# A change to a kernel

A Trainium2 kernel in raw Bass. Each change is traced through the code before it is run; then its result is given, and at the end why.

## The inputs

From the reference program:

~~~python
D_MODEL = 1024
BATCH = 1
SEQ = 512
DEPTH = 2
D_CONV = D_MODEL
CONV_WIDTH = 3
RET_HEADS = 4
RET_QK_DIM = 128
RET_V_DIM = 256
RET_QK = RET_HEADS * RET_QK_DIM
RET_V = RET_HEADS * RET_V_DIM
CHUNK = 128
ROPE_BASE = 10000.0
D_FF = 4 * D_MODEL
EPS = 1e-6
MAX_START = 1024
IN_SIZES = (D_CONV, D_CONV, D_CONV, RET_QK, RET_QK, RET_V, RET_V, D_MODEL, D_MODEL)
D_IN = 3 * D_CONV + 2 * RET_QK + 2 * RET_V + 2 * D_MODEL
DEPTH_2 = 1
GRID_W = 64
CTX_LEN = 256
N_MIXERS = 2
N_MOD = 6
NORM_EPS = 1e-6
NA_HEADS = 16
NA_HEAD_DIM = D_MODEL // NA_HEADS
NA_WIN_H = 8
NA_WIN_W = 16
HY_FILTER_WIDTH = 64
HY_EMB_DIM = 33
HY_BANDS = (HY_EMB_DIM - 1) // 2
HY_SHORT_WIDTH = 3
HY_DECAY_TARGET = 1e-2
HY_SHORT_DECAY_PCT = 0.3
HY_LONG_DECAY_PCT = 1.5
D_FF_2 = 2816
FFN_CONV_WIDTH = 3
_drawn_inputs = setup_inputs
def setup_inputs(seed=0):
    out = dict(first_inputs(seed))
    for name, value in second_inputs(seed + 1).items():
        if name != "x":
            out[name + "_2"] = value
    return out
def setup_inputs(seed=0):
    import zlib
    import numpy as np
    out = dict(_drawn_inputs(seed))
    spreads = {}
    factors = {'ret_norm': 6.576,
     'norm_final': 2.727,
     'l0_norm1_2': 7.842,
     'l0_na_q_gain_2': 8.0,
     'l0_na_k_gain_2': 8.0,
     'l0_na_rpb_2': 8.0,
     'l0_ffn_conv_b_2': 31.567,
     'l0_norm2_2': 8.0}
    for name, (base, spread) in spreads.items():
        noise = np.random.default_rng([zlib.crc32(name.encode()), seed]).standard_normal(out[name].shape)
        drawn = base * np.exp(spread * noise) if base else spread * noise
        out[name] = __import__('jax').numpy.asarray(drawn.astype(out[name].dtype))
    for name, factor in factors.items():
        out[name] = (out[name] * factor).astype(out[name].dtype)
    return out
~~~

## The kernel

This version passes the check below. Parts that the changes do not touch are left out, as marked.

~~~python
from contextlib import ExitStack
import numpy as np
import concourse.bass as bass
from concourse import mybir
F32 = mybir.dt.float32
F32R = mybir.dt.float32r
I32 = mybir.dt.int32
ACT = mybir.ActivationFunctionType
ALU = mybir.AluOpType
AX_X = mybir.AxisListType.X
P = 128
D = 1024
DT = D // P
S = 512
DEPTH = 2
# ... lines 16 to 18 left out
LOW_COLS = 2 * P
# ... lines 20 to 22 left out
FF = 4 * D
FF_GROUPS = FF // D
V_WIDE = 512
# ... lines 26 to 40 left out
JOB_FF = JOB_O + O_JOBS
FF_GROUP_JOBS = 2 * DT
LAYER_JOBS = JOB_FF + FF_GROUPS * FF_GROUP_JOBS
# ... lines 44 to 50 left out
TILE_FF = TILE_H2 + DT
LAYER_TILES = TILE_FF + FF_GROUPS * DT
# ... lines 53 to 58 left out
MOD_GROUP = MOD_LAYER // FF_GROUPS
MOD_CTX = 2 * DT // FF_GROUPS
MOD_REST = MOD_GROUP - MOD_CTX
MOD_ORDER = [t for g in range(FF_GROUPS) for t in
             [g * MOD_CTX + s for s in range(MOD_CTX)] + [2 * DT + g * MOD_REST + s for s in range(MOD_REST)]]
MOD_ORDER += range(2 * DT + FF_GROUPS * MOD_REST, MOD_TILES)
CTX = 256
GRID_W, GRID_H = 64, S // 64
NH, HD = 16, 64
WIN = 16
# ... lines 69 to 79 left out
HEAD_KEYS = S + CTX
# ... lines 81 to 90 left out
FAST = ((0, 1), (0, 2), (0, 3), (1, 1), (1, 2))
FAST_JOBS = {L * LAYER_JOBS + JOB_FF + g * FF_GROUP_JOBS + 2 * j: (L, g, j)
             for L, g in FAST for j in range(DT // 2)}
PAIR_OF = {n: i for i, n in enumerate(sorted(FAST_JOBS))}
HALF_T = S // 2
HALF_K = DT // 2
T1, T2, T3, T4 = range(4)
PIECES = ("A11", "S3", "S2", "S4", "A12", "S1", "A22")
PLACE = {"A11": 0, "S3": 1, "S2": 2, "S4": 3, "A12": 4, "S1": 6, "A22": 7}
# ... lines 100 to 139 left out
def build(nc, x, ctx_in, weights, mod_weights, params, positions, decay, key_mask, rpb, block_ones, ident, out):
# ... lines 141 to 144 left out
    with ctx:
        sem = lambda name: ctx.enter_context(nc.semaphore(name))
        KB = 1024
        base = -(-nc.sbuf_base // 64) * 64
        def at(name, offset, shape, dt=F32):
# ... lines 150 to 155 left out
        A_hi, A_lo, Af, Alf = pair("A", 48 * KB)
# ... lines 157 to 174 left out
        root_of = lambda h: Alf[:, RH + h, :]
# ... lines 176 to 179 left out
        set_hi = at("set_hi", 160 * KB, [2 * RING, V_WIDE], F32R)
        set_lo = at("set_lo", 176 * KB, [2 * RING, V_WIDE], F32R)
        set_lo_f = at("set_lo_f", 176 * KB, [2 * RING, V_WIDE])
# ... lines 183 to 236 left out
        stat = at("stat", 204 * KB + 4 * PARAMS + 512 + 8 * MOD_TILES + 256, [12])
        MIN, SUM, INV, IDLE = 0, 2, 4, 6
        CTX_BANK, SUM_BANK, SCORE_BANKS, TURN_BANK, OUT_BANK = 2, 3, (4, 5), 6, 7
        ps = ctx.enter_context(nc.psum_tensor("ps", [P, 8, 512], F32))
        NORM_BANK, MOD_BANK, TOKEN_BANK = 4, 5, 6
        mod_turns = ps[:, MOD_BANK:MOD_BANK + 3, :].rearrange("p b (s n) -> p (b s) n", n=P)
        RET_BANKS, VAR_BANK = (4, 5, 1), 0
        O_BANKS = (2, 6)
# ... lines 245 to 250 stand in the diff
        w_lo_ready = sem("w_lo_ready")
        jobs_done = sem("jobs_done")
        bank_free = sem("bank_free")
        tiles_ready = sem("tiles_ready")
        ev_ready = sem("ev_ready")
        ss_ready = sem("ss_ready")
        ms_ready = sem("ms_ready")
        rt_ready = sem("rt_ready")
# ... lines 259 to 306 left out
        mod_reduced = sem("mod_reduced")
# ... lines 308 to 336 left out
        piece_summed = {piece: sem(f"{piece}_summed") for piece in ("S1", "S2", "S3", "S4")}
        piece_high = {piece: sem(f"{piece}_high") for piece in PIECES if piece != "A22"}
        piece_low = {piece: sem(f"{piece}_low") for piece in PIECES if piece != "A22"}
        piece_used = {piece: sem(f"{piece}_used") for piece in PIECES if piece != "S4"}
        first_copied = sem("first_copied")
        second_kept = sem("second_kept")
        third_kept = sem("third_kept")
        c22_added = sem("c22_added")
        c21_added = sem("c21_added")
        diff_ready = sem("diff_ready")
        diff_scaled = sem("diff_scaled")
        t_whole = sem("t_whole")
# ... lines 349 to 354 stand in the diff
        def vector(which, m=0, who=0):
            if who:
                return mod_ctx[:, (which * DT + m) * 2:(which * DT + m) * 2 + 1]
            at_tile = MOD_ORDER.index(which * DT + m)
            return mod[:, at_tile * 2:at_tile * 2 + 1]
        def all_of(which, who=0):
            if who:
                return mod_ctx[:, 2 * which * DT:2 * (which + 1) * DT].rearrange(
# ... lines 363 to 366 left out
            first = MOD_ORDER.index(which * DT)
            return mod[:, 2 * first:2 * (first + DT)].rearrange("p (g s w) -> p g s w", s=MOD_CTX, w=2)[:, :, :, 0]
        def by_tile(ap, first, count, offset=0):
            return ap[:, offset + 2 * first:offset + 2 * (first + count)].rearrange("p (s w) -> p s w", w=2)[:, :, 0]
# ... lines 371 to 382 left out
        def job_of(T, kind):
            return ATT_JOB + 3 * T + ("k", "q", "v").index(kind)
        def ctx_values(T):
            return ps[:, CTX_BANK, CTX:2 * CTX] if T else ps[:, OUT_BANK, 0:CTX]
        def ctx_sums(T):
            return ps[:, CTX_BANK, CTX:2 * CTX] if T else ps[:, SUM_BANK, 0:CTX]
        def place(piece, pair):
            return PLACE[piece] + (2 * (pair % 2) if piece == "S4" else 0)
# ... lines 391 to 396 stand in the diff
            j, i = FAST_JOBS[n][2], PAIR_OF[n]
            if j == 0:
                engine.wait_ge(jobs_done, n + place(piece, i) // 2 + 1)
            elif piece == "S4":
                engine.wait_ge(jobs_done, n + 2)
            else:
                engine.wait_ge(piece_used[piece], i)
        def head_bias(head, kind):
# ... lines 405 to 410 left out
        def _(sp):
# ... lines 412 to 421 left out
            def load_rounds(first, last):
                with sp.Fori(first, last) as i:
# ... lines 424 to 426 left out
            def load(n):
                before = n - RING
                if before - before % 2 in PAIR_OF:
                    if before % 2 == 0:
                        sp.wait_ge(w_lo_ready, before + 2)
                        sp.wait_ge(piece_summed["S1"], PAIR_OF[before] + 1)
# ... lines 433 to 437 left out
            for L, g in FAST:
# ... lines 439 to 471 left out
        def _(pool):
            def low(n, q, hi=None, lo=None, first=False):
                if hi is None:
                    hi, lo = w_hi[:, q, :], w_lo[:, q, :]
                pool.wait_ge(w_hi_ready, n + 1)
                for c in range(V_WIDE if first else 0, BLK, LOW_COLS):
                    last = nc.gpsimd.tensor_tensor(lo[:, c:c + LOW_COLS], w_raw[:, q, c:c + LOW_COLS],
                                                   hi[:, c:c + LOW_COLS].bitcast(F32), ALU.subtract)
                last.then_inc(w_lo_ready, 1)
            def low_rounds(first, last):
                with pool.Fori(first, last) as i:
                    for q in range(RING):
                        low(i * RING + q, q)
            def piece_lows(piece, n):
                i = PAIR_OF[n]
                s = place(piece, i)
                whole = raw_of(piece, n) if piece[0] == "A" else set_lo_f[:, s, :]
                if piece == "S2":
                    pool.wait_ge(piece_summed["S4"], i + 1)
                if piece == "A22":
                    pool.wait_ge(w_hi_ready, n + 2)
                else:
                    pool.wait_ge(piece_high[piece], i + 1)
                for c in range(0, V_WIDE, LOW_COLS):
                    last = nc.gpsimd.tensor_tensor(set_lo[:, s, c:c + LOW_COLS], whole[:, c:c + LOW_COLS],
                                                   set_hi[:, s, c:c + LOW_COLS].bitcast(F32), ALU.subtract)
                if piece == "A22":
# ... lines 499 to 504 stand in the diff
                core = L * LAYER_JOBS + JOB_G + EARLY_G + RING - 1
                low_rounds(L * LAYER_JOBS // RING + (L == 0), core // RING)
                for n in range(core // RING * RING, core):
                    low(n, n % RING)
                for h in range(RH):
                    pool.wait_ge(o_copied, L * RH + (h + 1))
                    nc.gpsimd.tensor_tensor(Alf[:, h, :], Alf[:, h, :], Alf[:, RH + h, :],
                                            ALU.add).then_inc(squares_added, 1)
# ... lines 513 to 515 left out
                for g in range(FF_GROUPS):
                    n = L * LAYER_JOBS + JOB_FF + g * FF_GROUP_JOBS
                    if (L, g) not in FAST:
                        continue
                    low_rounds(done, n // RING)
                    for piece in ("A11", "S2", "A12", "S4", "A22"):
                        piece_lows(piece, n)
                    for j in range(DT // 2):
                        m = n + 2 * j
                        if j + 1 < DT // 2:
# ... lines 526 to 534 stand in the diff
                if head < 2:
                    pool.wait_ge(bias_cleared, 1)
                pool.wait_ge(toep_loaded[head % 2], (head // 2 + 1) * 16)
                if head >= BIAS_SLOTS:
                    T, a = divmod(head - BIAS_SLOTS, 2)
                    pool.wait_ge(min_ready, 2 * STEPS * T + 2 * (STEPS - 1) + a + 1)
                for kind in range(3):
                    n = REAL_KEYS[kind]
                    o = (head % BIAS_SLOTS) * BIAS_LEN + kind * KEYS + REAL[kind].start
                    t = TOEPLITZ_OFF[kind]
                    last = nc.gpsimd.tensor_tensor(
                        bias[:, o:o + n], mask_sb[:, MASK_OFF[kind]:MASK_OFF[kind] + n],
                        toeplitz[:, head % 2, t:t + n], ALU.subtract)
# ... lines 548 to 565 left out
        def _(pe):
# ... lines 567 to 571 left out
            def job(n, q, hi, lo, tiles, kt=DT, bank=None):
                pe.wait_ge(w_lo_ready, n + 1)
                pe.wait_ge(bank_free, n + 1)
                for k in range(kt):
                    if tiles is not None:
                        pe.wait_ge(tiles_ready, tiles + (k + 1))
                    mm = product(ps[:, q if bank is None else bank, :], (w_hi[:, q, k * P:(k + 1) * P], w_lo[:, q, k * P:(k + 1) * P]),
                                 (hi[:, k, :], lo[:, k, :]), k == 0, k == kt - 1)
                mm.then_inc(jobs_done, 1)
            def jobs(n0, count, hi, lo, tiles, kt=DT):
                with pe.Fori(0, count // RING) as i:
                    for q in range(RING):
                        job(n0 + i * RING + q, q, hi, lo, tiles, kt)
            def quarter(piece, n, dst, B, start=False):
                i = PAIR_OF[n]
                s = place(piece, i)
# ... lines 588 to 591 left out
                for k in range(HALF_K):
                    cols = slice(k * P, (k + 1) * P)
                    mm = product(dst, (set_hi[:, s, cols], set_lo[:, s, cols]), B(k), start and k == 0, k == HALF_K - 1, True)
                if piece == "S4":
# ... lines 596 to 598 left out
            def fast_pair(n, part):
                i, q = PAIR_OF[n], n % RING
# ... lines 601 to 609 left out
                elif part == 7:
                    quarter("S3", n, c21, T(T3), start=True)
                elif part == 6:
                    pe.wait_ge(first_copied, i + 1)
                    quarter("S2", n, c12, T(T2))
                elif part == 2:
                    pe.wait_ge(first_copied, i + 1)
                    quarter("A12", n, c11, B21)
                elif part == 5:
                    pe.wait_ge(second_kept, i + 1)
                    quarter("S1", n, c12, T(T1))
                elif part == 4:
                    pe.wait_ge(third_kept, i + 1)
                    quarter("A22", n, c21, T(T4))
                else:
                    pe.wait_ge(c22_added, i + 1)
                    quarter("S4", n, c12, B22)
            def norm_sum(v, by_token=False):
                pe.wait_ge(ss_ready, v + 1)
                if by_token:
                    if v:
                        pe.wait_ge(mod_reduced, v // 2 * FF_GROUPS)
# ... lines 632 to 640 left out
            def first_products():
                pe.wait_ge(h_high, 1)
                pe.wait_ge(first_split, 1)
                for t in range(TOK):
                    nc.tensor.matmul(ps[:, t, :], H_hi[:, 0, t * P:(t + 1) * P], w_hi[:, 0, 0:V_WIDE],
                                     start=True, stop=False)
                pe.wait_ge(tiles_ready, 1)
                for t in range(TOK):
                    nc.tensor.matmul(ps[:, t, :], H_lo[:, 0, t * P:(t + 1) * P], w_hi[:, 0, 0:V_WIDE],
                                     start=False, stop=False)
                pe.wait_ge(first_low, 1)
# ... lines 652 to 665 stand in the diff
                    mm.then_inc(jobs_done, 1)
            def value_jobs(L, n0, tiles):
                pe.wait_ge(bank_free, n0 + RING)
                for i in range(V_JOBS // RING):
                    if i == 1:
                        pe.wait_ge(rt_ready, 2 * L + 1)
                        if L:
                            pe.wait_ge(mod_read, L)
                    for q in range(RING):
# ... lines 675 to 679 left out
                        elif halves:
# ... lines 681 to 683 left out
                        for kk in range(1 if halves and q == 0 else 0, V_TILES):
# ... lines 685 to 687 left out
                            pe.wait_ge(tiles_ready, tiles + (k + 1))
# ... lines 689 to 694 left out
            def attention(L, n):
# ... lines 696 to 698 left out
                def scores(u):
                    h, j = divmod(u, TOK)
                    if j == 0:
                        pe.wait_ge(tiles_ready, L * LAYER_TILES + TILE_QK + 2 * (h + 1))
# ... lines 703 to 705 left out
                    product(ps[:, RET_BANKS[u % 3], 0:S - j * P], (A_hi[:, RH + h, k_tile], A_lo[:, RH + h, k_tile]),
                            (A_hi[:, h, j * P:S], A_lo[:, h, j * P:S]), True, True).then_inc(sc_ready, 1)
# ... lines 708 to 720 left out
                def variance(h):
# ... lines 722 to 724 left out
                    nc.tensor.matmul(ps[:, VAR_BANK, :], ones[:, :], Alf[:, h, :], start=True,
# ... lines 726 to 748 left out
            for L in range(DEPTH):
# ... lines 750 to 764 left out
                            job(n + JOB_MIX + i * RING + q, q, H_hi, H_lo, tiles + TILE_H)
                        else:
                            job(n + JOB_MIX + i * RING + q, q, B_hi, B_lo, tiles + TILE_BZ)
                jobs(n + JOB_O, O_JOBS, A_hi, A_lo, tiles + TILE_MIX)
                for g in range(FF_GROUPS):
                    hi, lo = (C_hi, C_lo) if (L, g) == (DEPTH - 1, FF_GROUPS - 1) else (A_hi, A_lo)
                    ng = n + JOB_FF + g * FF_GROUP_JOBS
                    ready = tiles + TILE_FF + g * DT
# ... lines 773 to 782 stand in the diff
                            fast_pair(m, 6)
                            if j:
                                fast_pair(m - 2, 3)
                            fast_pair(m, 5 if j == DT // 2 - 1 else 2)
# ... lines 787 to 796 stand in the diff
                            job(ng + DT + m, m % RING, hi, lo, None)
                    elif g == 0:
                        job(ng, 0, H_hi, H_lo, tiles + TILE_H2)
                        norm_sum(2 * L + 1)
                        for m in range(1, DT):
                            job(ng + m, m % RING, H_hi, H_lo, tiles + TILE_H2)
                    elif L == DEPTH - 1 and g == FF_GROUPS - 1:
                        for m in range(DT):
                            job(ng + m, m % RING, H_hi, H_lo, tiles + TILE_H2)
# ... lines 806 to 809 left out
                    else:
                        jobs(ng, DT, H_hi, H_lo, tiles + TILE_H2)
                    if (L, g) not in FAST:
                        jobs(ng + DT, DT, hi, lo, ready)
                    pe.wait_ge(mod_summed, L * FF_GROUPS + g + 1)
                    if L == 0 and g == 0:
                        pe.wait_ge(ident_loaded, 16)
                    pe.wait_ge(mod_reduced, L * FF_GROUPS + g)
# ... lines 818 to 827 left out
            def dense(T, kind, first, last):
                n = job_of(T, kind)
                if first == 0:
# ... lines 831 to 837 left out
                for k in range(first, last):
                    if T == 0 and kind == "k":
                        pe.wait_ge(tiles_ready, ATT_TILE + (k + 1))
# ... lines 841 to 844 left out
            def dense_ctx(T, kind):
# ... lines 846 to 853 left out
                elif T:
# ... lines 855 to 861 left out
            def head_sums(T, kind):
# ... lines 863 to 866 left out
                elif kind == "k":
# ... lines 868 to 888 left out
            def scores(g):
# ... lines 890 to 896 left out
                first = (T % 2) * HEAD_KEYS + KEY0[i]
                for a, (l, r) in enumerate(((0, 0), (0, 1), (1, 0))):
                    for head in range(2):
                        rows = slice(HD * head, HD * head + HD)
                        mm = nc.tensor.matmul(
                            ps[:, SCORE_BANKS[head], :], (q_hi, q_lo)[l][rows, T % 2, i * P:(i + 1) * P],
                            (k_hi, k_lo)[r][rows, first:first + 2 * step].rearrange("p (a n) -> p a n", n=step)[:, :, 0:KEYS],
# ... lines 904 to 932 left out
            def output(m, first, last):
                if first == 0:
# ... lines 935 to 941 left out
                for k in range(first, last):
                    pe.wait_ge(o_split, k + 1)
                    mm = product(ps[:, m, :], weight_tiles(WO_JOB + m, k), (B_hi[:, k, :], A_lo[:, k, :]),
# ... lines 945 to 947 left out
            def output_ahead(first, last):
                if first == 0:
                    pe.wait_ge(w_lo_ready, WO_JOB + WO_AHEAD + 1)
                    pe.wait_ge(min_ready, 2 * STEPS * TILES)
                for k in range(first, last):
                    pe.wait_ge(o_split, k + 1)
                    mm = product(ps[:, WO_BANK, :], (wo_hi[:, k * P:(k + 1) * P], wo_lo[:, k * P:(k + 1) * P]),
                                 (B_hi[:, k, :], A_lo[:, k, :]), k == 0, k == DT - 1)
# ... lines 956 to 964 left out
            def pair_job(n, q0, ready, counted, hi, lo):
                pe.wait_ge(w_lo_ready, n + q0 + 2)
                pe.wait_ge(bank_free, n + q0 + 2)
                for k in range(DT):
                    pe.wait_ge(ready, counted + k + 1)
                    for q in range(q0, q0 + 2):
                        mm = product(ps[:, q, :], weight_tiles(n + q, k), (hi[:, k, :], lo[:, k, :]),
# ... lines 972 to 990 left out
            pe.wait_ge(mod_reduced, DEPTH * FF_GROUPS)
# ... lines 992 to 1090 left out
            for k in range(DT):
                mm = product(ps[:, 1, :], (w5_hi[:, k * P:(k + 1) * P], w5_lo[:, k * P:(k + 1) * P]),
                             (B_hi[:, k, :], A_lo[:, k, :]), k == 0, k == DT - 1)
            mm.then_inc(jobs_done, 1)
            for m in range(WO_AHEAD + 2, DT):
                job(WO_JOB + m, m % RING, B_hi, A_lo, None)
            n, tile = FF2_ROUND * RING, ATT_TILE + 2 * DT
            for g, kt in enumerate(FF2_GROUPS):
                hi, lo = ((A_hi, A_lo), (B_hi, B_lo))[g % 2]
                if g == 0:
# ... lines 1101 to 1103 left out
                    pair_job(n, 2, tiles_ready, ATT_TILE + DT, H_hi, H_lo)
# ... lines 1105 to 1107 left out
                jobs(n + 2 * kt, DT, hi, lo, tile, kt)
# ... lines 1109 to 1111 left out
        def _(act):
# ... lines 1113 to 1168 left out
                    ahead(r, q)
            def piece_highs(piece, n):
                i = PAIR_OF[n]
                s = place(piece, i)
                if piece[0] == "A":
                    block = n + (piece[1] == "2")
                    act.wait_ge(w_loaded[block % RING], (block // RING + 1) * 16)
                    free_of(act, piece, n)
# ... lines 1177 to 1183 stand in the diff
                else:
                    high.then_inc(piece_high[piece], 1)
            def copy_first(n):
                q = n % RING
                act.wait_ge(piece_used["A11"], PAIR_OF[n] + 1)
                nc.scalar.activation(ps[:, q + 1, 0:HALF_T], ps[:, q, 0:HALF_T], ACT.Copy).then_inc(first_copied, 1)
            def keep_second(n):
                i = PAIR_OF[n]
                act.wait_ge(piece_used["S2"], i + 1)
# ... lines 1193 to 1195 left out
            def keep_third(n):
                i = PAIR_OF[n]
                act.wait_ge(piece_used["S3"], i + 1)
# ... lines 1199 to 1201 left out
            def squares_of(n, t):
                i, m = PAIR_OF[n], 2 * FAST_JOBS[n][2] + t
                act.wait_ge(bank_free, n + RING + 2 - t)
                nc.scalar.activation(Alf[:, m, :], E[:, t, :], ACT.Square)
                nc.scalar.activation(A_hi[:, m, :], E[:, t, :], ACT.Square).then_inc(e_squared, 1)
            def block_high(n, last_pair=None):
# ... lines 1208 to 1211 left out
                else:
                    act.wait_ge(piece_used["S3"], PAIR_OF[last_pair] + 1)
                nc.scalar.activation(w_hi[:, s, :], w_raw[:, s, :], ACT.Copy).then_inc(w_hi_ready, 1)
            def fast_up(n0):
                for j in range(DT // 2):
                    n = n0 + 2 * j
                    more = j + 1 < DT // 2
                    copy_first(n)
                    if j:
                        piece_highs("S1", n)
                    if more:
                        piece_highs("A11", n + 2)
                    keep_third(n)
                    if more:
                        piece_highs("S3", n + 2)
                    if j:
                        piece_highs("A22", n)
                    if not more:
# ... lines 1230 to 1233 left out
                    if more:
                        piece_highs("S2", n + 2)
                        piece_highs("S4", n + 2)
                    if j:
                        squares_of(n - 2, 0)
                    if more:
                        piece_highs("A12", n + 2)
# ... lines 1241 to 1245 left out
            def down_high(n0, m, L, g):
                if m + 3 < DT:
                    block_high(n0 + m + 3)
                elif (L, g + 1) in FAST:
                    first = n0 + DT
                    for piece in (("A11", "S3"), ("S2", "S4"), ("A12",))[m - 5]:
                        piece_highs(piece, first)
                    if m == DT - 1:
                        piece_highs("S1", first)
                        piece_highs("A22", first)
                else:
                    block_high(n0 + m + 3)
            def scaled_halves(L):
                gain = lambda k: par[:, PAR_NORM2 + L * PAR_LAYER + k:PAR_NORM2 + L * PAR_LAYER + k + 1]
                for k in range(HALF_K):
                    last = nc.scalar.activation(T_lo_f[:, T3, k, :], X[:, k, HALF_T:S], ACT.Copy, scale=gain(k))
                last.then_inc(diff_scaled, 1)
                act.wait_ge(diff_ready, L + 1)
                for k in range(HALF_K):
                    last = nc.scalar.activation(T_lo_f[:, T1, k, :], T_lo_f[:, T1, k, :], ACT.Copy, scale=gain(k))
# ... lines 1266 to 1283 left out
            def first_half(q, half):
                if q == 0 and half == 0:
                    act.wait_ge(first_weights_loaded, 16)
                elif q == 0 or half == 0:
# ... lines 1288 to 1292 left out
            for j in range(X_PARTS):
                part = slice(j * X_PART, (j + 1) * X_PART)
                for m in range(j * X_PART, (j + 1) * X_PART):
                    if m == 0:
                        act.wait_ge(first_tile_loaded, 16)
                    elif m == 1 or m % X_PART == 0:
# ... lines 1299 to 1312 left out
            for L in range(DEPTH):
# ... lines 1314 to 1326 left out
                def turned_high(job):
                    act.wait_ge(qk_turned, L * QK_JOBS + job + 1)
                    nc.scalar.activation(A_hi[:, qk_place(job), :], Alf[:, qk_place(job), :],
# ... lines 1330 to 1349 left out
                for h in range(RH):
                    act.wait_ge(pv_done, L * (RH * TOK) + TOK * (h + 1))
                    for t in range(2):
                        nc.scalar.activation(Clf[:, 2 * h + t, :], ps[:, O_BANKS[h % 2] + t, :], ACT.Copy)
                        sq = nc.scalar.activation(Alf[:, h + RH * t, :], ps[:, O_BANKS[h % 2] + t, :], ACT.Square)
# ... lines 1355 to 1367 left out
                for g in range(FF_GROUPS):
                    rg = r + (JOB_FF + g * FF_GROUP_JOBS) // RING
                    act.wait_ge(mod_used, L * FF_GROUPS + g + 1)
                    act.dma_start(mod_w[:, :, :], mod_weights[L * FF_GROUPS + g]).then_inc(mod_loaded, 16)
                    if (L, g) in FAST:
                        fast_up(rg * RING)
                    elif g == 0:
                        norm_round(rg, 2 * L + 1)
                        scaled_halves(L)
                        for q in range(RING):
                            ahead(rg + 1, q)
                            t_highs(L, (T3, T1, T2, T4)[q])
                    elif L == DEPTH - 1 and g == FF_GROUPS - 1:
# ... lines 1381 to 1397 left out
                    if g < FF_GROUPS - 1:
# ... lines 1399 to 1410 left out
            act.wait_ge(mod_used, DEPTH * FF_GROUPS + 1)
# ... lines 1412 to 1562 left out
        def _(dve):
            fence = dve.drain
            V = nc.vector
            def split(whole, hi, lo, ready=tiles_ready):
                fence()
                V.tensor_copy(hi, whole)
                fence()
                V.tensor_tensor(lo, whole, hi.bitcast(F32), ALU.subtract).then_inc(ready, 1)
# ... lines 1571 to 1581 left out
            def stream_low(v, m, gain):
                dve.wait_ge(h_high, v * DT + (m + 1))
                V.scalar_tensor_tensor(out=H_lo[:, m, :], in0=X[:, m, :], scalar=gain(m), in1=H_hi[:, m, :].bitcast(F32),
                                       op0=ALU.mult, op1=ALU.subtract).then_inc(tiles_ready, 1)
# ... lines 1586 to 1656 left out
            def first_low_half(q):
                dve.wait_ge(first_split, q + 1)
                V.tensor_tensor(w_lo[:, q, 0:V_WIDE], w_raw[:, q, 0:V_WIDE], w_hi[:, q, 0:V_WIDE].bitcast(F32),
                                ALU.subtract).then_inc(first_low, 1)
# ... lines 1661 to 1690 left out
            for L in range(DEPTH):
# ... lines 1692 to 1698 left out
                def value_low(tile):
                    dve.wait_ge(v_high, L * V_JOBS + tile + 1)
                    V.tensor_tensor(V_lo[:, tile % TOK, v_columns(tile)], centered(tile),
                                    V_hi[:, tile % TOK, v_columns(tile)].bitcast(F32),
                                    ALU.subtract).then_inc(tiles_ready, 1)
# ... lines 1704 to 1731 left out
                def turned_low(job):
                    m = qk_place(job)
                    dve.wait_ge(qk_high, L * QK_JOBS + job + 1)
                    V.tensor_tensor(A_lo[:, m, :], Alf[:, m, :], A_hi[:, m, :].bitcast(F32),
                                    ALU.subtract).then_inc(tiles_ready, 1)
                for job in range(QK_JOBS):
# ... lines 1738 to 1746 left out
                    V.tensor_tensor(Alf[:, qk_place(job), :], Cf[:, 0, :], Cf[:, 1, :], ALU.add).then_inc(qk_turned, 1)
# ... lines 1748 to 1816 left out
                with dve.Fori(0, PAIR_JOBS // RING) as i:
                    for q in range(0, RING, 2):
# ... lines 1819 to 1821 left out
                        V.tensor_tensor(Alf[:, i * 2 + q // 2, :], Af[:, q, :], ps[:, q + 1, :],
                                        ALU.mult).then_inc(bank_free, 1)
                with dve.Fori(0, PAIR_JOBS // RING) as i:
                    for q in range(0, RING, 2):
# ... lines 1826 to 1831 left out
                        V.tensor_tensor(Alf[:, m, :], Cf[:, 4, :], Alf[:, m, :], ALU.add)
                        split(Alf[:, m, :], A_hi[:, m, :], A_lo[:, m, :])
# ... lines 1834 to 1845 left out
                def ctx_low(m):
                    dve.wait_ge(hc_high, m + 1)
                    V.scalar_tensor_tensor(out=HC_lo[:, m, :], in0=HC_lo_f[:, m, :], scalar=vector(SH1, m, 1),
                                           in1=HC_hi[:, m, :].bitcast(F32), op0=ALU.add,
                                           op1=ALU.subtract).then_inc(hc_ready, 1)
                def t_diffs():
                    V.tensor_tensor(T_lo_f[:, T1, :, :], X[:, 0:HALF_K, HALF_T:S], X[:, 0:HALF_K, 0:HALF_T],
                                    ALU.subtract).then_inc(diff_ready, 1)
                def t_sums(t):
                    dve.wait_ge(diff_scaled, 2 * L + (1 if t == T3 else 2))
                    fence()
                    half = slice(0, HALF_T) if t == T4 else slice(HALF_T, S)
                    for k in range(HALF_K):
                        last = V.scalar_tensor_tensor(out=T_lo_f[:, t, k, :], in0=X[:, HALF_K + k, half],
                                                      scalar=column(PAR_NORM2 + HALF_K + k, L),
                                                      in1=T_lo_f[:, {T3: T3, T2: T1, T4: T2}[t], k, :],
                                                      op0=ALU.mult, op1=ALU.subtract)
                    last.then_inc(t_whole, 1)
                def t_lows(t):
                    dve.wait_ge(t_high, 4 * L + (2, 3, 1, 4)[t])
                    V.tensor_tensor(T_lo[:, t, :, :], T_lo_f[:, t, :, :], T_hi[:, t, :, :].bitcast(F32),
                                    ALU.subtract).then_inc(t_ready, 1)
# ... lines 1868 to 1885 stand in the diff
                            if opening:
                                t_step(s)
                            q, m = s % RING, i * RING + s
                            if context and s == 2:
                                dve.wait_ge(ctx_squared, 1)
                                V.tensor_reduce(ctx_sum[:, :], ctx_sq[:, :, :].rearrange("p k t -> p t k"), AX_X,
                                                ALU.add).then_inc(ctx_ss_ready, 1)
                            if context and s == 5:
# ... lines 1894 to 1901 left out
                            V.scalar_tensor_tensor(out=lo_f[:, m, :], in0=E[:, q % 2, :], scalar=0.0, in1=E[:, q % 2, :],
                                                   op0=ALU.max, op1=ALU.mult)
                            split(lo_f[:, m, :], hi[:, m, :], lo[:, m, :])
                def sum_of(piece, n):
                    i = PAIR_OF[n]
                    s = place(piece, i)
                    a11, a12 = (w_raw[:, n % RING, h * V_WIDE:(h + 1) * V_WIDE] for h in range(2))
                    a21, a22 = (w_raw[:, (n + 1) % RING, h * V_WIDE:(h + 1) * V_WIDE] for h in range(2))
# ... lines 1910 to 1927 stand in the diff
                    dve.wait_ge(third_kept, i + 1)
                    dve.wait_ge(piece_used["S1"], i + 1)
                    V.tensor_tensor(second_out[:, HALF_T:S], ps[:, n % RING + 1, 0:HALF_T], kept[:, 1, :],
                                    ALU.add).then_inc(c22_added, 1)
                def second_of(n):
                    i = PAIR_OF[n]
                    dve.wait_ge(piece_used["A22"], i + 1)
# ... lines 1935 to 1945 stand in the diff
                def fast_low(n, t):
# ... lines 1947 to 1953 stand in the diff
                        more = j + 1 < DT // 2
                        if j:
                            add_c22(n - 2)
                            sum_of("S1", n)
                        if more:
                            sum_of("S3", n + 2)
                        if j:
# ... lines 1961 to 1973 stand in the diff
                    first_of(last)
                    fast_low(last, 1)
                    fast_low(last, 0)
                def first_pair(n, m):
                    if m == 4:
                        sum_of("S3", n)
                    elif m == 5:
                        sum_of("S2", n)
                        sum_of("S4", n)
                        sum_low("S3", n)
                    elif m == 7:
                        sum_of("S1", n)
                        sum_low("S1", n)
                def mod_step(g, k):
                    if k == 0:
                        dve.wait_ge(mod_loaded, (L * FF_GROUPS + g + 1) * 16)
# ... lines 1990 to 1998 left out
                                                          scalar=cond[:, k, who:who + 1], in1=acc,
                                                          op0=ALU.mult, op1=ALU.add)
                    return step
                def ff_down(rg, g):
                    last_group = g == FF_GROUPS - 1
                    gain = lambda m: column(PAR_NORM1 + m, L + 1)
                    for m in range(DT):
                        step = mod_step(g, m)
# ... lines 2007 to 2012 stand in the diff
                            fence()
                        elif L == DEPTH - 1:
                            if m < 6:
                                ctx_block(2 + m)
                            if m == 6:
                                ctx_low(DT - 1)
                            if m:
                                finish_last(m - 1)
                        elif m:
# ... lines 2022 to 2024 left out
                    elif last_group:
                        finish_stream(2 * L + 2, DT - 1, gain).then_inc(ss_ready, 1)
                for g in range(FF_GROUPS):
                    rg = r + (JOB_FF + g * FF_GROUP_JOBS) // RING
                    very_last = (L, g) == (DEPTH - 1, FF_GROUPS - 1)
                    if (L, g) in FAST:
                        fast_up(rg * RING)
                    else:
                        ff_up(rg, *((C_hi, C_lo, Clf) if very_last else (A_hi, A_lo, Alf)),
                              context=very_last, opening=g == 0)
                    ff_down(rg + DT // RING, g)
                    dve.wait_ge(mod_used, L * FF_GROUPS + g + 2)
                    first = (L * FF_GROUPS + g) * MOD_GROUP
                    reduced = V.tensor_reduce(by_tile(mod, first, MOD_GROUP), mod_turns[:, 0:MOD_GROUP, :], AX_X, ALU.add)
# ... lines 2039 to 2041 left out
                    reduced.then_inc(mod_reduced, 1)
# ... lines 2043 to 2056 left out
                else:
# ... lines 2058 to 2061 left out
                    V.tensor_tensor(by_step[:, :, :, 1], all_of(SH2), by_step[:, :, :, 0].bitcast(F32),
                                    ALU.subtract).then_inc(shift_split, 1)
# ... lines 2064 to 2076 left out
            def shifted_low(m, count, shift):
                dve.wait_ge(h_high, (DEPTH * 2 + (shift == SH2)) * DT + count + 1)
                V.scalar_tensor_tensor(out=H_lo[:, m, :], in0=Hlf[:, m, :], scalar=vector(shift, m),
                                       in1=H_hi[:, m, :].bitcast(F32), op0=ALU.add,
                                       op1=ALU.subtract).then_inc(tiles_ready, 1)
# ... lines 2082 to 2107 left out
            def item_parts(T, kind):
                if kind == "q":
                    return [x[:, T % 2, :] for x in (q_lo_f, q_hi, q_lo)]
                first = (T % 2) * HEAD_KEYS + (S if kind == "kc" else 0)
                return [x[:, first:first + (CTX if kind == "kc" else S)] for x in (k_lo_f, k_hi, k_lo)]
            def item_scaled(T, kind):
                root, gain = {"kc": (sq_kc, par[:, PAR_KG:PAR_KG + 1]), "k": (sq_k, par[:, PAR_KG:PAR_KG + 1]),
                              "q": (sq_q, gains[:, 3 * DT:3 * DT + 1])}[kind]
                whole = item_parts(T, kind)[0]
# ... lines 2117 to 2120 left out
                V.scalar_tensor_tensor(out=whole, in0=whole, scalar=gain, in1=root[:, :], op0=ALU.mult, op1=ALU.mult)
            def item_split(T, kind):
                whole, hi, lo = item_parts(T, kind)
                split(whole, hi, lo, item_ready[kind])
# ... lines 2125 to 2145 left out
            def values_turned(T, part):
                first, count = 4 * part, 4 - part
                dve.wait_ge(v_mm, 2 * T + part + 1)
                V.tensor_copy(v_sb[:, T % 2, first:first + count, :].rearrange("p a v -> p (a v)"),
                              ps[:, SUM_BANK, 0:count * P]).then_inc(v_ready, 1)
            def output(T):
# ... lines 2152 to 2154 left out
                V.tensor_tensor(A_lo[:, T, :], ps[:, OUT_BANK, :], B_hi[:, T, :].bitcast(F32),
                                ALU.subtract).then_inc(o_split, 1)
# ... lines 2157 to 2195 left out
            def wo_part(m):
                fence()
                dve.wait_ge(wo_high, m + 1)
                V.scalar_tensor_tensor(out=C_lo[:, m, :], in0=X[:, m, :], scalar=gains[:, 2 * DT + m:2 * DT + m + 1],
                                       in1=C_hi[:, m, :].bitcast(F32), op0=ALU.mult,
                                       op1=ALU.subtract).then_inc(wo_parts, 1)
# ... lines 2202 to 2228 left out
            for g, kt in enumerate(FF2_GROUPS):
                hi, lo, lo_f = ((A_hi, A_lo, Alf), (B_hi, B_lo, Blf))[g % 2]
                def pair(i, t):
# ... lines 2232 to 2250 left out
                    split(lo_f[:, k, :], hi[:, k, :], lo[:, k, :])
# ... lines 2252 to 2277 left out
def hybrid_stream(w_in, w_conv_out, w_ret_out, w_o, w_up, w_down):
    t = tiles_of(w_in)
    conv_b, conv_c, conv_u = t[0:DT], t[DT:2 * DT], t[2 * DT:3 * DT]
    at = 3 * DT
# ... lines 2282 to 2289 left out
    for i in range(FF_GROUPS):
# ... lines 2291 to 2313 left out
def key_masks():
    masks = []
    for tile, kind in ((0, 0), (1, 1), (3, 2)):
        qc = tile * (P // GRID_H) + np.arange(P) // GRID_H
        kc = (KEY0[tile] + np.arange(KEYS)) // GRID_H
        first = np.clip(qc - WIN // 2, 0, GRID_W - WIN)[:, None]
        masks.append(np.where((kc >= first) & (kc < first + WIN), 0.0, MASKED)[:, REAL[kind]])
# ... lines 2321 to 2372 left out
~~~

## The check

Each version is built for the chip and then run in the instruction-level simulator with its race detector on. The run must end, and the outputs must be finite and agree with the reference within bounds. A version can fail by a data race, a semaphore race, a deadlock, NaN or inf, wrong values, a read of memory that it has not written, or a refusal by the build. The simulator fills memory that was never written with NaN and refuses most reads of bytes that still belong to an earlier tile.

## Change 1, to the kernel above

~~~diff
--- before.py
+++ after.py
@@ -245,6 +245,7 @@
         WO_BANK, SHIFT_BANK = 5, 6
         EARLY_BANKS = (0, 6)
         THIRD_BANK = (4, 7)
+        SUM_OF_BANK = {"S3": 5, "S4": 5, "S2": 6, "S1": 6}
         WARM_UP = 14
         w_loaded = [sem(f"w_loaded{q}") for q in range(RING)]
         w_hi_ready = sem("w_hi_ready")
@@ -349,6 +350,7 @@
         t_high = sem("t_high")
         t_ready = sem("t_ready")
         e_squared = sem("e_squared")
+        early_lows = sem("early_lows")
         conv_ready = sem("conv_ready")
         out_stored = sem("out_stored")
         by_group = mod[:, :].rearrange("p (g s w) -> p g s w", s=MOD_GROUP, w=2)
@@ -391,6 +393,10 @@
         def raw_of(piece, n):
             block, half = {"A11": (0, 0), "A12": (0, 1), "A22": (1, 1)}[piece]
             return w_raw[:, (n + block) % RING, half * V_WIDE:(half + 1) * V_WIDE]
+        def sum_place(piece, n):
+            if FAST_JOBS[n][2] == 0:
+                return set_lo_f[:, place(piece, PAIR_OF[n]), :]
+            return ps[:, SUM_OF_BANK[piece], :]
         def halves(ap):
             return ap.rearrange("p (a n) -> p a n", n=HALF_T)
         def free_of(engine, piece, n):
@@ -499,6 +505,13 @@
                     last.then_inc(w_lo_ready, 2)
                 else:
                     last.then_inc(piece_low[piece], 1)
+            def tile_lows(n, t):
+                m = 2 * FAST_JOBS[n][2] + t
+                pool.wait_ge(e_squared, 2 * PAIR_OF[n] + 2 - t)
+                for c in range(0, S, LOW_COLS):
+                    last = nc.gpsimd.tensor_tensor(A_lo[:, m, c:c + LOW_COLS], Alf[:, m, c:c + LOW_COLS],
+                                                   A_hi[:, m, c:c + LOW_COLS].bitcast(F32), ALU.subtract)
+                last.then_inc(early_lows, 1)
             for n in range(RING):
                 low(n, n, first=n < 2)
             for L in range(DEPTH):
@@ -526,9 +539,10 @@
                             piece_lows("A11", m + 2)
                         if j:
                             piece_lows("A22", m)
+                            tile_lows(m - 2, 1)
+                            tile_lows(m - 2, 0)
                         if j + 1 < DT // 2:
-                            for piece in ("S2", "S4", "A12"):
-                                piece_lows(piece, m + 2)
+                            piece_lows("A12", m + 2)
                     done = (n + DT) // RING
                 low_rounds(done, (L + 1) * LAYER_JOBS // RING)
             def head_biases(head):
@@ -652,14 +666,17 @@
                 for t in range(TOK):
                     nc.tensor.matmul(ps[:, t, :], H_hi[:, 0, t * P:(t + 1) * P], w_lo[:, 0, 0:V_WIDE],
                                      start=False, stop=False)
-            def down_part(n, first, last, hi, lo, ready):
+            def down_part(L, g, n, first, last, hi, lo, ready):
                 q = n % RING
                 if first == 0:
                     pe.wait_ge(w_lo_ready, n + 1)
                     pe.wait_ge(bank_free, n + 2 - n % 2)
                 for at in range(first, last):
                     k = READY_ORDER[at]
-                    pe.wait_ge(tiles_ready, ready + at + 1)
+                    if at < 6:
+                        pe.wait_ge(early_lows, 6 * FAST.index((L, g)) + at + 1)
+                    else:
+                        pe.wait_ge(tiles_ready, ready + at + 1)
                     mm = product(ps[:, q, :], (w_hi[:, q, k * P:(k + 1) * P], w_lo[:, q, k * P:(k + 1) * P]),
                                  (hi[:, k, :], lo[:, k, :]), at == 0, at == DT - 1)
                 if last == DT:
@@ -773,10 +790,11 @@
                     if (L, g) in FAST:
                         if g == 1:
                             pe.wait_ge(t_ready, 4 * (L + 1))
-                        pe.wait_ge(mod_reduced, L * FF_GROUPS + g)
                         pairs = [ng + 2 * j for j in range(DT // 2)]
                         for j, m in enumerate(pairs):
                             fast_pair(m, 1)
+                            if j == 1:
+                                pe.wait_ge(mod_reduced, L * FF_GROUPS + g)
                             fast_pair(m, 7)
                             if j:
                                 fast_pair(m - 2, 4)
@@ -787,10 +805,10 @@
                             fast_pair(m, 2 if j == DT // 2 - 1 else 5)
                         fast_pair(pairs[-1], 4)
                         fast_pair(pairs[-1], 3)
-                        down_part(ng + DT, 0, 6, hi, lo, ready)
-                        down_part(ng + DT + 1, 0, 6, hi, lo, ready)
-                        down_part(ng + DT, 6, DT, hi, lo, ready)
-                        down_part(ng + DT + 1, 6, DT, hi, lo, ready)
+                        down_part(L, g, ng + DT, 0, 6, hi, lo, ready)
+                        down_part(L, g, ng + DT + 1, 0, 6, hi, lo, ready)
+                        down_part(L, g, ng + DT, 6, DT, hi, lo, ready)
+                        down_part(L, g, ng + DT + 1, 6, DT, hi, lo, ready)
                         for m in range(2, DT):
                             if m == 2:
                                 pe.wait_ge(bank_free, ng + DT + m + 2)
@@ -1177,7 +1195,9 @@
                     whole = raw_of(piece, n)
                 else:
                     act.wait_ge(piece_summed[piece], i + 1)
-                    whole = set_lo_f[:, s, :]
+                    if FAST_JOBS[n][2]:
+                        free_of(act, piece, n)
+                    whole = sum_place(piece, n)
                 high = nc.scalar.activation(set_hi[:, s, :], whole, ACT.Copy)
                 if piece == "A22":
                     high.then_inc(w_hi_ready, 2)
@@ -1868,18 +1888,12 @@
                 def t_step(s):
                     if s == 0:
                         t_diffs()
-                    elif s == 1:
+                    elif s == 2:
                         t_sums(T3)
-                    elif s == 2:
+                    elif s == 4:
                         t_sums(T2)
-                        t_lows(T3)
-                    elif s == 3:
+                    elif s == 6:
                         t_sums(T4)
-                        t_lows(T1)
-                    elif s == 5:
-                        t_lows(T2)
-                    elif s == 6:
-                        t_lows(T4)
                 def ff_up(rg, hi, lo, lo_f, context=False, opening=False):
                     with dve.Fori(0, 1 if context or opening else DT // RING) as i:
                         for s in range(DT if context or opening else RING):
@@ -1910,18 +1924,18 @@
                     if piece == "S3":
                         for b in range(n, n + 2):
                             dve.wait_ge(w_loaded[b % RING], (b // RING + 1) * 16)
-                    else:
-                        fence()
-                    free_of(dve, piece, n)
-                    a, b, op = {"S3": (a11, a21, ALU.subtract), "S2": (a22, set_lo_f[:, place("S3", i), :], ALU.subtract),
-                                "S4": (a12, set_lo_f[:, place("S2", i), :], ALU.subtract),
+                    fence()
+                    if FAST_JOBS[n][2] == 0:
+                        free_of(dve, piece, n)
+                    a, b, op = {"S3": (a11, a21, ALU.subtract), "S2": (a22, sum_place("S3", n), ALU.subtract),
+                                "S4": (a12, sum_place("S2", n), ALU.subtract),
                                 "S1": (a21, a22, ALU.add)}[piece]
-                    V.tensor_tensor(set_lo_f[:, s, :], a, b, op).then_inc(piece_summed[piece], 1)
+                    V.tensor_tensor(sum_place(piece, n), a, b, op).then_inc(piece_summed[piece], 1)
                 def sum_low(piece, n):
                     i = PAIR_OF[n]
                     s = place(piece, i)
                     dve.wait_ge(piece_high[piece], i + 1)
-                    V.tensor_tensor(set_lo[:, s, :], set_lo_f[:, s, :], set_hi[:, s, :].bitcast(F32),
+                    V.tensor_tensor(set_lo[:, s, :], sum_place(piece, n), set_hi[:, s, :].bitcast(F32),
                                     ALU.subtract).then_inc(piece_low[piece], 1)
                 def add_c22(n):
                     i = PAIR_OF[n]
@@ -1935,11 +1949,15 @@
                     V.tensor_tensor(second_out[:, 0:HALF_T], ps[:, THIRD_BANK[i % 2], 0:HALF_T], kept[:, 0, :],
                                     ALU.add).then_inc(c21_added, 1)
                     fence()
+                    if i:
+                        dve.wait_ge(e_squared, 2 * i - 1)
                     V.scalar_tensor_tensor(out=E[:, 1, :], in0=second_out[:, :], scalar=0.0, in1=rstd[:, :],
                                            op0=ALU.max, op1=ALU.mult).then_inc(bank_free, 1)
                 def first_of(n):
                     q = n % RING
                     dve.wait_ge(jobs_done, n + 2 + RING)
+                    if PAIR_OF[n]:
+                        dve.wait_ge(e_squared, 2 * PAIR_OF[n])
                     V.scalar_tensor_tensor(out=halves(E[:, 0, :]), in0=ps[:, q:q + 2, 0:HALF_T],
                                            scalar=0.0, in1=halves(rstd[:, :]), op0=ALU.max,
                                            op1=ALU.mult).then_inc(bank_free, 1)
@@ -1947,7 +1965,7 @@
                     m = 2 * FAST_JOBS[n][2] + t
                     dve.wait_ge(e_squared, 2 * PAIR_OF[n] + 2 - t)
                     V.tensor_tensor(A_lo[:, m, :], Alf[:, m, :], A_hi[:, m, :].bitcast(F32),
-                                    ALU.subtract).then_inc(tiles_ready, 1)
+                                    ALU.subtract).then_inc(tiles_ready, DT - 1 if t else 1)
                 def fast_up(n0):
                     for j in range(DT // 2):
                         n = n0 + 2 * j
@@ -1961,13 +1979,14 @@
                             sum_low("S1", n)
                             second_of(n - 2)
                         if more:
+                            sum_low("S3", n + 2)
                             sum_of("S2", n + 2)
+                            sum_low("S2", n + 2)
                             sum_of("S4", n + 2)
-                            sum_low("S3", n + 2)
                         if j:
                             first_of(n - 2)
-                            fast_low(n - 2, 1)
-                            fast_low(n - 2, 0)
+                        if more:
+                            sum_low("S4", n + 2)
                     last = n0 + DT - 2
                     add_c22(last)
                     second_of(last)
@@ -2007,6 +2026,8 @@
                         if m == DT - 1:
                             step.then_inc(mod_summed, 1)
                         add_to_stream(rg + m // RING, m // RING, m % RING)
+                        if g == 0 and 0 < m < 5:
+                            t_lows((T3, T1, T2, T4)[m - 1])
                         if (L, g + 1) in FAST:
                             first_pair((rg + DT // RING) * RING, m)
                         if not last_group:
~~~

### Trace

1. The hunks in order.
   - `SUM_OF_BANK` puts S3 and S4 in PSUM bank 5, and S2 and S1 in bank 6.
   - `early_lows` is a new semaphore.
   - `sum_place` gives SBUF for a group's first pair and PSUM for the other pairs.
   - Pool gains `tile_lows`, which writes A_lo and increments `early_lows`. It loses S2 and S4 lows for pairs j>=1.
   - `down_part` waits on `early_lows` for its first six tiles.
   - PE's `mod_reduced` wait moves to j==1, before part 7.
   - ACT runs `free_of` for the sums of pairs j>=1.
   - The T sums move to steps 2, 4 and 6, and `t_lows` moves into `ff_down`.
   - DVE's sums go through `sum_place`, and DVE gains the S2 and S4 lows.
   - E gets two `e_squared` guards.
   - `fast_low` adds `DT - 1` for t=1.

2. Are the PSUM operands legal? S2 reads a22 in SBUF and S3 in bank 5. S4 reads a12 in SBUF and S2 in bank 6. `sum_low` reads one bank and `set_hi`. Each has one PSUM tensor input, all are fp32, and Pool reads none of them, since its remaining sum pieces belong to first pairs in SBUF. Legal.

3. Does bank 5 or 6 collide or get overwritten early? For pair j+1, DVE writes S3 to bank 5, and `sum_low("S3")` waits `piece_high["S3"]`, so ACT's read has ended. Then S2 goes to bank 6 and `sum_low("S2")` waits ACT again. S4 then replaces S3 in bank 5. `sum_low("S4")` ends the trip and waits ACT's S4 read. The next trip writes S1 to bank 6, whose S2 readers are finished, and then the following S3 to bank 5, whose S4 readers are finished. `fence()` now stands before every sum. The banks hold.

4. Does the moved `mod_reduced` wait expose the mod banks? `mod_turns` covers banks 5 to 7. Each group has four pairs, so j=0 has even i and `THIRD_BANK[0]` is 4, while j=1 takes bank 7. Part 7 of j=1 follows the wait. DVE itself reduced the mod banks, after waiting `mod_used`, before it writes bank 5. This closes.

5. Is E safe without the old `fast_low` waits? For pair i, E[:,1] waits 2i-1, the first square of pair i-1. E[:,0] waits 2i, the second. With i=1 these are 1 and 2. The counts agree.

6. Do the tile counts add up? A group has pairs j=0..3. Pool runs `tile_lows` for pairs 0, 1 and 2, six increments, and `down_part` waits `6 * FAST.index + at + 1` for at<6. The last pair adds 7 then 1 to `tiles_ready`, in total 8; at=6 needs 7 and at=7 needs 8. Good, and A_lo for the last pair stays on DVE.

7. Do the T operands keep their order? `t_sums(T2)` reads T1 and `t_sums(T4)` reads T2 before any `t_lows` now. The lows run at m=1..4 in the order T3, T1, T2, T4, matching t_high counts 1, 2, 3, 4. PE asks for 4(L+1) only at g=1. ACT waits for T4's sum at DVE step 6, after it has issued all four `ahead` calls, so jobs 4 and 5 are not starved. No cycle appears.

8. Do the set slots stay guarded? ACT now runs `free_of` before writing `set_hi`, and DVE writes `set_lo` after `piece_high`, so the guard carries over. For S4 the guard is `jobs_done >= n + 2`. Its place alternates between 3 and 5, so for j=2 and 3 the last user of a slot is pair i-2. The bytes are safe, but this guard says nothing about pair i-1.

9. Who increments `piece_low` now? For S3 and S1 only DVE does. For S2 and S4, Pool increments for j=0 through `for piece in ("A11", "S2", "A12", "S4", "A22")`, and DVE increments for j=1, 2, 3. Before the change both came from Pool's queue. Is DVE's increment for pair 1 ordered after Pool's for pair 0?
   - S2: DVE waits `piece_high["S2"] >= 2`; ACT gave that after `piece_used["S2"] >= 1`; PE's use of pair 0's S2 depends on its Pool low. This is a chain.
   - S4: DVE waits `piece_high["S4"] >= 2`. ACT's `free_of` there is `jobs_done >= n0 + 4`, which with the RING offset of 4 seen in `first_of` covers only jobs through n0-1, the previous down phase. It does not cover pair 0.

10. Can another path order S4? ACT at j=0 runs `copy_first`, A11, `keep_third`, S3, `keep_second`, S2, S4 highs. These depend on pair 0's A11, S3 and S2 having been used by PE. PE's order at j=0 is parts 1, 7, 6, then 2 and 5; S4 is part 3, issued at j=1 as `fast_pair(m - 2, 3)`. Pool's order is A11, S2, A12, S4, so completion of its S2 low does not imply its S4 low. DVE at j=0 has neither `first_of` nor `add_c22` before `sum_low("S4", n0 + 2)`. The loads of pair 1 depend on the ring's earlier blocks. No printed line orders Pool's S4 increment before DVE's.

11. What does it reach? PE's quarter for pair 0's S4 needs `piece_low["S4"]` at 1 in the first group (the wait is in left-out lines 588 to 591, but `piece_low` has no other evident purpose). DVE's increment for pair 1 can supply that 1 while Pool is still to write `set_lo[:, 3, :]`. The Trainium skill's architecture page says engines run in parallel and synchronise only through semaphores. Pool is usually ahead, having started in the preceding down phase, so values may be right in timing; the order is nevertheless missing. At the next group, Pool's S4 waits a new `piece_high`, which follows DVE's S4 sum in DVE's queue after its earlier increments. Only the step from pair 0 to pair 1 is open.

12. Banks, E, T operands and tile counts close. The place left is `piece_low["S4"]`, incremented by two engines with no chain between pair 0 and pair 1. The forecast is a semaphore race, with some doubt from the left-out waits in `quarter` and `fast_pair`; a data race on the S4 low is the same fault's second face.

Verdict before the run: it fails with a semaphore race (chance of passing: 32 in 100).

### Result

The version passed the check. It also gave the right result on a Trainium2 chip.

## Why change 1 passed

A near version failed with a data race:

~~~text
RaceCondition: Single-core race (core 0)
WRITE(E_97) without proper synchronization with prior op READ(E_97) which is Activation instruction #273, but this WRITE is only synchronized with Activation instructions through #271.
Prior Instruction I-12825 : ACT Activation out=[dt.float32r@A_hi_54_set+2048:[[4096, 128], [1, 512]]] in=[dt.float32@E_97_set:[[2048, 128], [1, 512]], 0, 1, 0] func=ActivationFunctionType.Square  update:S[e_squared]++1
[cut]
~~~

From that version to this one:

~~~diff
--- before.py
+++ after.py
@@ -1950,4 +1950,6 @@
                                     ALU.add).then_inc(c21_added, 1)
                     fence()
+                    if i:
+                        dve.wait_ge(e_squared, 2 * i - 1)
                     V.scalar_tensor_tensor(out=E[:, 1, :], in0=second_out[:, :], scalar=0.0, in1=rstd[:, :],
                                            op0=ALU.max, op1=ALU.mult).then_inc(bank_free, 1)
@@ -1955,4 +1957,6 @@
                     q = n % RING
                     dve.wait_ge(jobs_done, n + 2 + RING)
+                    if PAIR_OF[n]:
+                        dve.wait_ge(e_squared, 2 * PAIR_OF[n])
                     V.scalar_tensor_tensor(out=halves(E[:, 0, :]), in0=ps[:, q:q + 2, 0:HALF_T],
                                            scalar=0.0, in1=halves(rstd[:, :]), op0=ALU.max,
~~~

The easiest place to break is E. Before the change, DVE's `fast_low` waited on `e_squared` for each of ACT's squares before later writes to E. For pairs 0 to 2 of a group that work is now Pool's `tile_lows`, so DVE loses the wait.

The near version shows the gap. Its message names ACT's Square, which reads E at no offset and writes `A_hi` at element 2048. A row of `A_hi` has 4096 elements and a tile 512, so this is tile 4: pair j=2, t=0. The unsynchronised write is likely `first_of(last)`. In earlier trips ACT issues later piece highs, which DVE awaits. In the last trip `more` is false, and DVE awaits no ACT signal issued after `squares_of(n - 2, 0)`.

This version adds `dve.wait_ge(e_squared, 2 * PAIR_OF[n])`. For i=3 it waits for 6, which is pair 2's second square. `dve.wait_ge(e_squared, 2 * i - 1)` waits for 5 and guards `E[:, 1, :]` likewise.

The deciding rule comes from the message: a write must be synchronised with the prior read on another engine. The skill's architecture page agrees that engines synchronise only through semaphores. The chip result was also right.

The trace in hindsight. Step 11 went wrong, and with it the verdict in step 12. Step 10 is right that no printed line orders Pool's increment of `piece_low["S4"]` before DVE's, but step 11 assumed that this let PE read pair 0's S4 low too early. It did not follow what PE awaits before its S4.

At j=1 PE runs `fast_pair(m - 2, 4)`, pair 0's A22, before `fast_pair(m - 2, 3)`, its S4. A22 has no `piece_low`. Pool signals its low by `last.then_inc(w_lo_ready, 2)`, and Pool handles `("A11", "S2", "A12", "S4", "A22")` in that order. PE's wait for A22's low must stand in the left-out lines 588 to 591. Given that wait, pair 0's S4 low is done before PE reaches S4, so DVE's early increment cannot release PE onto unfinished bytes. Pair 1's count of 2 then needs both increments.

Step 5 had the right counts for E, but did not say why a guard is needed or that the last pair is the exposed one.

To carry over. When a wait moves with its work to another engine, find the old engine's later writes that relied on it, especially in the last trip. When two engines share a counter, also check what the waiting engine has already awaited.
